# A change to a kernel

A Trainium2 kernel in raw Bass. Each change is traced through the code before it is run; then its result is given, and at the end why.

## The inputs

From the reference program:

~~~python
D_MODEL = 1024
BATCH = 1
SEQ = 512
DEPTH = 2
CHUNK = 64
N_MIXERS = 2
N_SSD_LAYERS = (DEPTH + 1) // 2
N_SWA_LAYERS = DEPTH // 2
EPS = 1e-6
D_FF = 4 * D_MODEL
SSD_HEAD_DIM = 64
SSD_INNER = (3 * D_MODEL) // 2
SSD_HEADS = SSD_INNER // SSD_HEAD_DIM
SSD_GROUPS = 4
SSD_STATE = 128
SSD_CONV = 4
SSD_GN = SSD_GROUPS * SSD_STATE
SSD_CONV_DIM = SSD_INNER + 2 * SSD_GN
SSD_IN = SSD_INNER + SSD_CONV_DIM + SSD_HEADS
SWA_HEAD_DIM = 64
SWA_Q_HEADS = D_MODEL // SWA_HEAD_DIM
SWA_KV_HEADS = 4
SWA_WINDOW = 128
SWA_WINDOW_CHUNKS = SWA_WINDOW // CHUNK
SWA_Q_WIDTH = SWA_Q_HEADS * SWA_HEAD_DIM
SWA_KV_WIDTH = SWA_KV_HEADS * SWA_HEAD_DIM
SWA_IN = SWA_Q_WIDTH + 2 * SWA_KV_WIDTH
MEM_TOKENS = 256
MEM_HEADS = 4
MEM_HEAD_DIM = 128
MEM_WIDTH = MEM_HEADS * MEM_HEAD_DIM
REL_BUCKETS = 32
REL_MAX_DIST = 128
kernel_name = "hybrid_ssd_swa_sink_memxattn_trunk"
~~~

The reference program's inputs, by name, type and shape:

~~~text
x: float32 [1, 512, 1024]
mem: float32 [1, 256, 1024]
ssd_w_in: float32 [1, 1024, 4632]
ssd_conv_w: float32 [1, 4, 2560]
ssd_conv_b: float32 [1, 2560]
ssd_dt_bias: float32 [1, 24]
ssd_A_log: float32 [1, 24]
ssd_D: float32 [1, 24]
ssd_gate_norm: float32 [1, 1536]
ssd_w_out: float32 [1, 2048, 1024]
swa_w_in: float32 [1, 1024, 2048]
swa_sinks: float32 [1, 16]
swa_w_out: float32 [1, 1536, 1024]
rel_bias: float32 [32, 16]
mem_norm: float32 [2, 1024]
w_mem_kv: float32 [2, 1024, 1024]
norm_mix_pre: float32 [2, 1024]
norm_mix_post: float32 [2, 1024]
norm_mlp_pre: float32 [2, 1024]
norm_mlp_post: float32 [2, 1024]
w_up: float32 [2, 1024, 4096]
w_down: float32 [2, 4096, 1024]
~~~

## The kernel

This version passes the check below. Parts that the changes do not touch are left out, as marked.

~~~python
import math
from contextlib import ExitStack
import numpy as np
import concourse.bass as bass
from concourse import mybir
F32 = mybir.dt.float32
F32R = mybir.dt.float32r
ALU = mybir.AluOpType
ACT = mybir.ActivationFunctionType
AX = mybir.AxisListType
P = 128
T, D, FF, M = 512, 1024, 4096, 256
KT, NT, MT = D // P, T // P, M // P
EPS = 1e-6
HD, SH, SG, SR = 64, 24, 4, 6
SI = SH * HD
# ... lines 17 to 19 left out
QH, KVH, CH = 16, 4, 64
NCH = T // CH
MH = 4
# ... lines 23 to 27 left out
B_X, N_X, G_X = 8, 8, 5
B_W0, N_W0 = 13, 13
# ... lines 30 to 39 left out
R_RAW, R_ABS, R_E, R_1E, R_LN, R_E1, R_T, R_Q, R_DT, R_DA, R_CS, R_AFT, R_TOT, R_A = range(14)
U0 = [0, 16, 24, 32, 40]
# ... lines 42 to 49 left out
def build(nc, a, out):
    ctx = ExitStack()
    with ctx:
# ... lines 53 to 58 left out
        def put(name, shape, dt=F32, off=None):
            size = int(np.prod(shape[1:])) * 4
            where = at[0] if off is None else pool + int(off * 1024)
            assert where + size <= base + ARENA, name
            if off is None:
                at[0] += (size + 31) // 32 * 32
            return nc.alloc_sbuf_tensor_at(name, shape, dt, offset=where)
# ... lines 66 to 70 left out
        memKT = [put(f"memKT{i}", [P, MH, M]) for i in range(2)]
        memV = [put(f"memV{i}", [P, MT, MH * P]) for i in range(2)]
        ident = put("ident", [P, P])
        upper = put("upper", [P, P])
        after = put("after", [P, P])
# ... lines 76 to 79 left out
        small = put("small", [P, 14, NT * SH])
# ... lines 81 to 85 left out
        rcol = put("rcol", [P, 2, NT])
        bcast = put("bcast", [P, 3, SH])
# ... lines 88 to 90 left out
        x_tok = put("x_tok", [P, NT, D], F32, 0)
# ... lines 92 to 102 left out
        sz = put("sz", [P, NT, 3, 512], F32, 0)
        sz_t = sz[:, :, :, :].rearrange("p t a n -> p t (a n)")
        xbcT = put("xbcT", [P, G_X, 4, T], F32, 24)
        xbc_t = xbcT[:, :, :, :].rearrange("p j b t -> p (j b) t")
        qmT0 = put("qmT0", [P, MH, T], F32, 24)
        mp0 = [put(f"mp0{i}", [P, 2, M], F32, 32 + 2 * i) for i in range(2)]
        mpT0 = [put(f"mpT0{i}", [P, MT, T], F32, 36 + 4 * i) for i in range(2)]
        ymhi0 = put("ymhi0", [P, MH, T], F32R, 64)
        ymlo0 = put("ymlo0", [P, MH, T], F32R, 72)
        conv = [put(f"conv{i}", [P, T], F32, 84 + 2 * i) for i in range(4)]
        tanh = [put(f"tanh{i}", [P, T], F32, 80 + 2 * i) for i in range(2)]
        dtw = put("dtw", [P, KT, SH], F32, 85)
        dthi = put("dthi", [P, KT, SH], F32R, 86)
        dtlo = put("dtlo", [P, KT, SH], F32R, 87)
        dtT = put("dtT", [SH, T], F32, 88)
        Xdt = put("Xdt", [P, SH, HD], F32, 80)
        yacc = put("yacc", [P, SH, HD], F32, 94)
        Xdec = [put(f"Xdec{i}", [P, SR, HD], F32, 100 + 1.5 * i) for i in range(2)]
        yoff = put("yoff", [P, SR, HD], F32, 103)
        ysq = put("ysq", [P, SR * HD], F32, 104.5)
# ... lines 123 to 130 stand in the diff
        outT = put("outT", [P, 2, 4, T], F32, 0)
        out_t = outT[:, :, :, :].rearrange("p j b t -> p (j b) t")
        sq = [put(f"sq{i}", [P, T], F32, 16 + 2 * i) for i in range(2)]
        ub = [put(f"ub{i}", [P, T], F32, 20 + 2 * i) for i in range(2)]
        rstd = put("rstd", [P, T], F32, 88)
        sqsum = put("sqsum", [P, T], F32, 90)
# ... lines 137 to 139 left out
        V = put("V", [P, NT, KVH * CH], F32, 8)
        V2 = put("V2", [P, NT, KVH * CH], F32, 12)
        qmT1 = put("qmT1", [P, MH, T], F32, 16)
# ... lines 143 to 146 left out
        ymhi1 = put("ymhi1", [P, MH, T], F32R, 92)
        ymlo1 = put("ymlo1", [P, MH, T], F32R, 100)
# ... lines 149 to 155 left out
        o_tok = put("o_tok", [P, NT, D], F32, 24)
        g_mem, g_mix_pre, g_mix_post, g_mlp_pre, g_mlp_post = (
            [par[:, 16 * j + 8 * i:16 * j + 8 * i + 8] for i in range(2)] for j in range(5))
        g_gate = par[:, 80:92]
        conv_w = par[:, 92:172].rearrange("p (w j b) -> p w j b", w=TAPS, b=4)
        conv_b = par[:, 172:192].rearrange("p (j b) -> p j b", b=4)
        G = [ctx.enter_context(nc.psum_tensor(f"G{i}", [P, 512], F32)) for i in range(4)]
        X = [ctx.enter_context(nc.psum_tensor(f"X{i}", [P, 512], F32)) for i in range(4)]
        Ybank, Obank, Sbank = [X[2], G[1]], [X[3], G[2]], G[0]
        raw_in = [sem(f"raw_in{i}") for i in range(2)]
        hi_done, lo_done = sem("hi_done"), sem("lo_done")
        panel_done = sem("panel_done")
# ... lines 168 to 187 left out
        z_tanh, conv_step, conv_ready, x_tanh, xbc_done = (
            sem(n) for n in ("z_tanh", "conv_step", "conv_ready", "x_tanh", "xbc_done"))
# ... lines 190 to 192 left out
        cs_mm, cs_exp = sem("cs_mm"), sem("cs_exp")
        s_tr, s_xread, s_bread, s_cb, s_cbm = (
            sem(n) for n in ("s_tr", "s_xread", "s_bread", "s_cb", "s_cbm"))
        s_in, s_seg, s_exp, s_m = sem("s_in"), sem("s_seg"), sem("s_exp"), sem("s_m")
        s_xdec, s_st, s_state, s_decayed = (
            sem(n) for n in ("s_xdec", "s_st", "s_state", "s_decayed"))
        s_off, s_y, s_yread, s_gated, s_gsq = (
            sem(n) for n in ("s_off", "s_y", "s_yread", "s_gated", "s_gsq"))
        gate_root, gate_done = sem("gate_root"), sem("gate_done")
        y_tr, y_hi, y_lo = sem("y_tr"), sem("y_hi"), sem("y_lo")
        ma_s, ma_neg, ma_exp, ma_p, ma_tr, ma_pT, ma_o, ma_hi, ma_lo = (
            sem(n) for n in ("ma_s", "ma_neg", "ma_exp", "ma_p", "ma_tr", "ma_pT", "ma_o", "ma_hi", "ma_lo"))
# ... lines 205 to 211 left out
        def group_ready(eng, n, p_end, b):
            if b < 3:
                eng.wait_ge(out_ready, 3 * n + b + 1)
            else:
                eng.wait_ge(panel_done, p_end)
        block = ctx.enter_context(nc.Block())
        @block.sync
        def _(sp):
            def load(src, blk, q):
                if not (isinstance(blk, int) and 4 * blk + q < 2):
                    sp.wait_ge(lo_done, 4 * blk + q - 1)
                sp.dma_start(raw[q % 2][:, :, :], src).then_inc(raw_in[q % 2], 16)
            def view(w, c0, groups):
                return w[:, c0:c0 + 512 * groups].rearrange("(q k p) (j n) -> q j p k n", k=2, p=P, n=512)
            sp.dma_start(mem_tok[:, :, :], a["mem"][0].rearrange("(t p) d -> p t d", p=P)).then_inc(mem_in, 16)
            v = [view(a["w_mem_kv"][i], 0, 2) for i in range(2)]
            for q in range(2):
                load(v[0][q, 0], B_MEM, q)
            sp.dma_start(x_tok[:, :, :], a["x"][0].rearrange("(t p) d -> p t d", p=P)).then_inc(x_in, 16)
            for n in range(4):
                for q in range(4):
                    if 4 * n + q >= 2:
                        load(v[n // 2][q, n % 2], B_MEM + n, q)
            v = view(a["ssd_w_in"][0], C_QM0, 1)
            for q in range(4):
                load(v[q, 0], B_Q0, q)
            v = view(a["ssd_w_in"][0], 0, G_Z)
            with sp.Fori(0, G_Z) as j:
                for q in range(4):
                    load(v[q, j], B_Z + j, q)
            v = view(a["ssd_w_in"][0], SI, G_X)
            with sp.Fori(0, G_X) as j:
# ... lines 244 to 252 stand in the diff
                for f in range(2):
                    with sp.Fori(0, 4) as j:
                        for q in range(4):
                            load(up[q, 4 * f + j], blk + 8 * f + j, q)
                    with sp.Fori(0, 2) as j:
                        for q in range(8):
                            load(down[f, q, j], blk + 8 * f + 4 + 2 * j + q // 4, q % 4)
            mlp(0, B_F0)
            v = view(a["swa_w_in"][0], QH * CH, 1)
            for q in range(4):
                load(v[q, 0], B_KV, q)
            for blk, c0 in ((B_QA, 0), (B_Q1, (QH + 2 * KVH) * CH), (B_QB, 512)):
                v = view(a["swa_w_in"][0], c0, 1)
                for q in range(4):
                    load(v[q, 0], blk, q)
            v = view(a["swa_w_out"][0], 0, 2)
            for n in range(12):
                load(v[n % 6, n // 6], B_W1 + n // 4, n % 4)
            mlp(1, B_F1)
            o = out[0].rearrange("(t p) d -> p t d", p=P)
            for x in range(KT // 2):
                cols = slice(2 * P * x, 2 * P * x + 2 * P)
                for half in range(2):
                    sp.wait_ge(o_copied[half], x + 1)
                sp.dma_start(o[:, :, cols], o_tok[:, :, cols]).then_inc(o_sent, 16)
            sp.wait_ge(o_sent, 16 * (KT // 2))
        @block.gpsimd
        def _(ps):
            ps.memset(ident[:, :], 0.0).then_inc(pool_step, 1)
            ps.memset(upper[:, :], 1.0).then_inc(pool_step, 1)
            ps.memset(after[:, :], 1.0).then_inc(pool_step, 1)
            ps.wait_ge(pool_step, 3)
            ps.affine_select(out=ident[:, :], in_=ident[:, :], compare_op=ALU.not_equal, fill=1.0,
                             base=0, pattern=[[-1, P]], channel_multiplier=1).then_inc(consts, 1)
            ps.memset(mean[:, :], 1.0 / D).then_inc(consts, 1)
            ps.affine_select(out=upper[:, :], in_=upper[:, :], compare_op=ALU.is_ge, fill=0.0,
                             base=0, pattern=[[1, P]], channel_multiplier=-1).then_inc(consts, 1)
            ps.affine_select(out=after[:, :], in_=after[:, :], compare_op=ALU.is_gt, fill=0.0,
                             base=0, pattern=[[-1, P]], channel_multiplier=1).then_inc(consts, 1)
            ps.memset(ones[:, :], 1.0).then_inc(consts, 1)
# ... lines 293 to 298 stand in the diff
                gh = slice(SR * g, SR * g + SR)
                ps.wait_ge(s_state, u - SG + 1)
                ps.wait_ge(s_off, u - SG + 1)
                ps.tensor_tensor(state[:, gh, :], state[:, gh, :],
                                 tot[:, c, gh].unsqueeze(2).to_broadcast([P, SR, HD]),
                                 ALU.mult).then_inc(s_decayed, 1)
            for c in range(NT):
                for g in range(SG):
                    u = SG * c + g
                    for r in range(2):
                        h0 = SR * g + 3 * r
                        if u >= 1:
                            ps.wait_ge(s_seg, 2 * u + r - 1)
                        ps.tensor_tensor(seg_in[r][:, :, :], upper[:, :].unsqueeze(1).to_broadcast([P, 3, P]),
                                         dA[:, c, h0:h0 + 3].unsqueeze(2).to_broadcast([P, 3, P]),
                                         ALU.mult).then_inc(s_in, 1)
                    if SG < u <= SG * (NT - 1):
                        decay(u - 1)
                    if c == NT - 1:
                        continue
                    gh = slice(SR * g, SR * g + SR)
                    ps.wait_ge(s_xread, 6 * (c + 1))
                    if u >= 2:
                        ps.wait_ge(s_st, u - 1)
                    ps.tensor_tensor(Xdec[u % 2][:, :, :], Xdt[:, gh, :],
                                     aft[:, c, gh].unsqueeze(2).to_broadcast([P, SR, HD]),
                                     ALU.mult).then_inc(s_xdec, 1)
            def add_squares(m):
                for k in range(1, KT):
                    ps.wait_ge(hsq_ready, 8 * (m - 2) + k + 1)
                    if k >= 2:
                        ps.wait_ge(hsq_added, 7 * (m - 2) + k - 1)
                    ps.tensor_tensor(sqsum[:, :], sqsum[:, :], sq[k % 2][:, :], ALU.add).then_inc(hsq_added, 1)
            add_squares(2)
            add_squares(3)
            for b in (2, 3):
                ps.wait_ge(bank_free[b], N_KV + 1)
            ps.tensor_copy(V2[0:CH, :, :], V[0:CH, :, :]).then_inc(v2_done, 1)
            ps.tensor_copy(V2[CH:P, 1:NT, :], V[CH:P, 0:NT - 1, :]).then_inc(v2_done, 1)
            add_squares(4)
        @block.scalar
        def _(act):
# ... lines 341 to 351 left out
            act.dma_start(dtw[:, :, :], a["ssd_w_in"][0][:, C_DT:C_DT + SH]
                          .rearrange("(k p) n -> p k n", p=P)).then_inc(dtw_in, 16)
            for j, name in enumerate(("ssd_dt_bias", "ssd_A_log", "ssd_D")):
                act.dma_start(bcast[:, j, :], a[name].to_broadcast([P, SH])).then_inc(bc_in, 16)
            act.dma_start(sink_row[:, :], a["swa_sinks"].to_broadcast([P, QH])).then_inc(sink_in, 16)
            def hi(blk, q):
# ... lines 358 to 360 left out
                if not (isinstance(blk, int) and blk == 0):
                    act.wait_ge(panel_done, 4 * blk + q - 3)
                act.activation(whi[q][:, :, :], raw[q % 2][:, :, :], ACT.Copy).then_inc(hi_done, 1)
# ... lines 364 to 376 left out
            def u_hi(c0, dst, bufs):
                for k in range(KT):
                    act.wait_ge(u_ready, c0 + k + 1)
                    act.activation(dst[:, k, :], bufs[k % 2][:, 0:dst.shape[2]], ACT.Copy).then_inc(uhi_ready, 1)
            def root_column(n):
                act.wait_ge(cmean_ready, n + 1)
                act.activation(rcol[:, 0, :], X[0][:, 0:NT], ACT.Sqrt, bias=eps[:, 0:1]).then_inc(croot_ready, 1)
            def root_row(m):
                root_column(2 * m - 3)
                act.wait_ge(rrow_ready, 2 * m - 2)
                act.activation(rstd[:, :], X[1][:, :], ACT.Copy).then_inc(rstd_ready, 1)
            def pre_norm(m, gain):
                for k in range(KT):
                    act.wait_ge(h_ready, 8 * m + k + 1)
                    act.activation(uhi[:, k, :], hT[:, k, :], ACT.Copy, scale=gain[:, k:k + 1]).then_inc(uhi_ready, 1)
# ... lines 392 to 399 left out
            def mem_copy(i, j):
                n = 2 * i + j
                for b in range(4):
                    group_ready(act, N_MEM + n, 4 * (B_MEM + n) + 4, b)
                    dst = memKT[i][:, b, :] if j == 0 else memV[i][:, b // 2, M * (b % 2):M * (b % 2) + M]
                    act.activation(dst, G[b][:, 0:M], ACT.Copy).then_inc(bank_free[b], 1)
# ... lines 406 to 409 left out
            act.activation(rel_t[:, :], X[3][0:QH, 256:256 + REL], ACT.Copy).then_inc(rel_sb, 1)
# ... lines 411 to 426 left out
            u_hi(U0[1], uhi, ub0)
# ... lines 428 to 430 left out
            act.activation(dthi[:, :, :], dtw[:, :, :], ACT.Copy).then_inc(dthi_done, 1)
            def memory_exp(i, mp, B, n):
# ... lines 433 to 435 left out
                for t in range(2):
                    j = 2 * n + t
                    act.activation(mp[n % 2][:, t, :], B[n % 2][:, M * t:M * t + M], ACT.Exp,
                                   bias=msum[:, 1, j:j + 1], accum_out=msum[:, 2, j:j + 1]).then_inc(ma_exp, 1)
            def memory_step(i, mp, mpT, yh, B, n):
                h, tp = divmod(n, 2)
                act.wait_ge(ma_tr, 8 * i + n + 1)
                act.activation(mpT[h % 2][:, :, 256 * tp:256 * tp + 256],
                               B[2][:, :].rearrange("p (m n) -> p m n", m=MT), ACT.Copy).then_inc(ma_pT, 1)
                if n + 1 < 2 * MH:
# ... lines 446 to 448 left out
            def memory_out(i, yh, B, h):
                act.wait_ge(ma_o, 4 * i + h + 1)
                act.activation(yh[:, h, :], B[3][:, :], ACT.Copy).then_inc(ma_hi, 1)
            ahead(B_Q0)
            for b in range(4):
                group_ready(act, N_Q0, 4 * B_Q0 + 4, b)
                act.activation(qmT0[:, b, :], G[b][:, :], ACT.Copy, scale=float(P) ** -0.5).then_inc(bank_free[b], 1)
            for j in range(G_Z):
                for q in range(4):
                    ahead(B_Z + j, (q,))
                    n = 4 * j + q - 2
                    if n == -2:
                        act.wait_ge(dt_mm, 1)
                        act.activation(dtT[:, :], X[1][0:SH, :], ACT.Copy).then_inc(dt_copied, 1)
                        act.wait_ge(bc_in, 48)
                        act.activation(small[:, R_A, 0:SH], bcast[:, 1, :], ACT.Exp).then_inc(dt_act, 1)
                        act.wait_ge(dt_dve, 2)
                        act.activation(small[:, R_E, :], small[:, R_ABS, :], ACT.Exp, scale=-1.0).then_inc(dt_act, 1)
                        act.wait_ge(dt_dve, 3)
                        act.activation(small[:, R_LN, :], small[:, R_1E, :], ACT.Ln).then_inc(dt_act, 1)
                    elif n == -1:
                        memory_exp(0, mp0, X, 0)
                    elif n < 2 * MH:
                        memory_step(0, mp0, mpT0, ymhi0, X, n)
                    elif n == 2 * MH:
                        memory_out(0, ymhi0, X, MH - 1)
                for b in range(4):
                    group_ready(act, N_Z + j, 4 * (B_Z + j) + 4, b)
# ... lines 477 to 482 stand in the diff
                    act.activation(tanh[b % 2][:, :], conv[b][:, :], ACT.Tanh).then_inc(x_tanh, 1)
            def x_group(j, before):
                for q in range(4):
                    ahead(B_X + j, (q,))
                    if before and q % 2:
                        x_tanh_pair(j - 1, q - 1)
                for b in range(4):
                    group_ready(act, N_X + j, 4 * (B_X + j) + 4, b)
                    act.activation(xbcT[:, j, b, :], G[b][:, :], ACT.Copy)
                    if before:
                        act.wait_ge(xbc_done, 4 * j + b - 3)
                    act.activation(conv[b][:, :], G[b][:, :], ACT.Identity, scale=conv_w[:, TAPS - 1, j, b:b + 1],
                                   bias=conv_b[:, j, b:b + 1]).then_inc(bank_free[b], 1)
            act.wait_ge(ma_lo, MH)
            act.wait_ge(rel_out, 16)
            x_group(0, False)
            with act.Fori(1, G_X) as j:
# ... lines 500 to 508 stand in the diff
                act.activation(ysq[:, :], sz_t[:, c, 384 * g:384 * g + 384], ACT.Square,
                               accum_out=gsum[:, 0, u:u + 1]).then_inc(s_gsq, 1)
            for c in range(NT):
                act.wait_ge(s_tr, 4 * c + 4)
                if c > 0:
                    act.wait_ge(s_st, SG * c)
                act.activation(Btok[:, :, :], G[3][:, :].rearrange("p (a n) -> p a n", a=SG),
                               ACT.Copy).then_inc(s_bread, 1)
                for g in range(SG):
# ... lines 518 to 526 stand in the diff
                            act.wait_ge(s_gsq, u - 2)
                        gate_square(u - 2)
            for u in (14, 15):
                act.wait_ge(s_gsq, u)
                gate_square(u)
            act.wait_ge(s_gsq, 16)
            act.activation(gsum[:, 1, :], gsum[:, 0, :], ACT.Sqrt, bias=eps[:, 0:1],
                           scale=SG / SI).then_inc(gate_root, 1)
            act.wait_ge(rel_out, 16)
# ... lines 536 to 544 stand in the diff
                act.activation(buf, src, ACT.Square).then_inc(psq_ready, 1)
            def out_proj(n0, blk, pan, m):
                act.activation(eps[:, 4:5], eps[:, 0:1], ACT.Sqrt)
                for j in range(2):
# ... lines 549 to 554 stand in the diff
                        act.wait_ge(bank_free[b], n0 + j + 1)
                        post_square(m, 4 * j + b, sq[b % 2][:, :], outT[:, j, b, :])
            def mlp(i, n0, blk):
                def up(f, j, first=False):
                    if first:
                        ahead(blk, (1, 2))
# ... lines 561 to 567 left out
                    def hid_hi(b):
                        act.wait_ge(hidsq_done, c + b + 1)
                        act.activation(hidhi[:, j, b, :], sq[b % 2][:, :], ACT.Copy).then_inc(hhi_done, 1)
# ... lines 571 to 578 left out
                for f in range(2):
                    with act.Fori(1 - f, 4) as j:
                        up(f, j)
                    for j in range(2):
# ... lines 583 to 585 left out
                        for b in range(4):
                            if f == 0:
                                group_ready(act, n, 4 * b0 + 8, b)
                                act.activation(outT[:, j, b, :], G[b][:, :], ACT.Copy).then_inc(bank_free[b], 1)
# ... lines 590 to 592 left out
            out_proj(N_W0, B_W0, 8, 0)
# ... lines 594 to 603 left out
            for b in (2, 3):
                group_ready(act, N_KV, 4 * B_KV + 4, b)
                for t in (2 * b - 4, 2 * b - 3):
                    va = act.activation(V[:, t, :], G[b][:, 256 * (t % 2):256 * (t % 2) + 256],
                                        ACT.Copy, scale=rcol[:, 1, t:t + 1])
                va.then_inc(bank_free[b], 1)
            def w_exp(u):
                w = P if u % NCH else CH
                act.wait_ge(a_neg, u + 1)
                act.activation(satt[:, 2, 4 * u:4 * u + 4], satt[:, 4, 4 * u:4 * u + 4], ACT.Exp).then_inc(a_exp, 1)
# ... lines 614 to 617 left out
            def w_out(u):
                hf, c = divmod(u, NCH)
                act.wait_ge(a_o, u + 1)
                act.activation(y1hi[:, 4 * hf:4 * hf + 4, CH * c:CH * c + CH],
                               X[3][:, 0:256].rearrange("p (r q) -> p r q", r=4), ACT.Copy).then_inc(a_hi, 1)
            def w_step(u):
                w = P if u % NCH else CH
                act.wait_ge(a_tr, u + 1)
                act.activation(pT[u % 2][0:w, :, :, :],
                               X[2][0:w, :].rearrange("p (r s q) -> p r s q", r=4, s=2), ACT.Copy).then_inc(a_pT, 1)
# ... lines 628 to 651 left out
            for k in range(0, KT, 2):
                act.wait_ge(o_tr, k + 1)
                act.activation(o_tok[:, :, P * k:P * k + P], G[k % 4][:, :].rearrange("p (t n) -> p t n", t=NT),
                               ACT.Copy).then_inc(o_copied[0], 1)
        @block.vector
        def _(dve):
# ... lines 658 to 692 left out
            def root_diagonal(n):
                dve.wait_ge(croot_ready, n + 1)
                link(dve.reciprocal(rcol[:, 1, :], rcol[:, 0, :]))
                dve.tensor_tensor(ub[1][:, :].rearrange("p (t n) -> p t n", t=NT),
                                  ident[:, :].unsqueeze(1).to_broadcast([P, NT, P]),
                                  rcol[:, 1, :].unsqueeze(2).to_broadcast([P, NT, P]), ALU.mult).then_inc(diag_ready, 1)
            def post_norm(m, gain, gain_pre=None, blk=None):
                def u_lo(k):
                    dve.wait_ge(uhi_ready, U0[m + 2] + k + 1)
# ... lines 702 to 787 left out
            def memory_lo(i, yh, yl, B, h):
                dve.wait_ge(ma_hi, 4 * i + h + 1)
                dve.tensor_tensor(yl[:, h, :], B[3][:, :], yh[:, h, :].bitcast(F32), ALU.subtract).then_inc(ma_lo, 1)
            def memory_step(i, mp, yh, yl, B, n):
                h, tp = divmod(n, 2)
                j = 2 * n
                dve.wait_ge(ma_exp, 16 * i + 2 * n + 2)
# ... lines 795 to 797 left out
                if n + 1 < 2 * MH:
# ... lines 799 to 802 left out
            for j in range(G_Z):
                for q in range(4):
# ... lines 805 to 810 left out
                    elif n < 2 * MH:
                        memory_step(0, mp0, ymhi0, ymlo0, X, n)
                    elif n == 2 * MH:
                        memory_lo(0, ymhi0, ymlo0, X, MH - 1)
# ... lines 815 to 818 left out
            def convolve_pair(g, b0):
                for b in (b0, b0 + 1):
                    dve.wait_ge(bank_free[b], N_X + g + 1)
# ... lines 822 to 829 left out
            def silu_pair(g, b0):
                for b in (b0, b0 + 1):
                    dve.wait_ge(x_tanh, 4 * g + b + 1)
                    dve.scalar_tensor_tensor(out=xbcT[:, g, b, :], in0=tanh[b % 2][:, :], scalar=1.0,
                                             in1=conv[b][:, :], op0=ALU.add, op1=ALU.mult).then_inc(xbc_done, 1)
            ahead(B_X)
            with dve.Fori(1, G_X) as j:
                for q in range(4):
                    ahead(B_X + j, (q,))
# ... lines 839 to 841 left out
                        silu_pair(j - 1, q - 1)
            for b in (0, 2):
                convolve_pair(G_X - 1, b)
                silu_pair(G_X - 1, b)
            cs, dt = by_tile(R_CS), by_tile(R_DT)
            def masked(u):
# ... lines 848 to 856 stand in the diff
                gh = slice(SR * g, SR * g + SR)
                if c > 0:
                    dve.wait_ge(s_off, u - SG + 1)
                    dve.tensor_tensor(yoff[:, :, :], Obank[g % 2][:, 0:384].rearrange("p (h d) -> p h d", d=HD),
                                      cs[:, c, gh].unsqueeze(2).to_broadcast([P, SR, HD]), ALU.mult)
                dve.wait_ge(s_y, u + 1)
                dve.tensor_tensor(yacc[:, gh, :], Ybank[g % 2][:, 0:384].rearrange("p (h d) -> p h d", d=HD),
                                  yacc[:, gh, :], ALU.add).then_inc(s_yread, 1)
                dve.wait_ge(s_yread, u + 1)
                if c > 0:
                    link(dve.tensor_tensor(yacc[:, gh, :], yacc[:, gh, :], yoff[:, :, :], ALU.add))
                zv = sz_t[:, c, 384 * g:384 * g + 384]
                dve.scalar_tensor_tensor(out=zv, in0=yacc[:, gh, :].rearrange("p h d -> p (h d)"), scalar=0.5,
                                         in1=zv, op0=ALU.mult, op1=ALU.mult).then_inc(s_gated, 1)
                if c < NT - 1:
                    dve.wait_ge(s_st, u + 1)
                    new = Sbank[:, 0:384].rearrange("p (h d) -> p h d", d=HD)
                    if c == 0:
                        dve.tensor_copy(state[:, gh, :], new).then_inc(s_state, 1)
                    else:
# ... lines 877 to 882 stand in the diff
                    dve.wait_ge(s_xdec, SG * c)
                    dve.wait_ge(s_gated, SG * c)
                for j in range(3):
                    dve.wait_ge(s_tr, 4 * c + j + 1)
                    hs = slice(8 * j, 8 * j + 8)
                    xv = G[j][:, :].rearrange("p (h d) -> p h d", d=HD)
                    dve.tensor_tensor(Xdt[:, hs, :], xv, dt[:, c, hs].unsqueeze(2).to_broadcast([P, 8, HD]),
                                      ALU.mult).then_inc(s_xread, 1)
                    dve.tensor_tensor(yacc[:, hs, :], xv, bcast[:, 2, hs].unsqueeze(2).to_broadcast([P, 8, HD]),
# ... lines 892 to 894 left out
                dve.tensor_tensor(CBm[:, :, :], G[3][:, :].rearrange("p (g l) -> p g l", g=SG),
                                  upper[:, :].unsqueeze(1).to_broadcast([P, SG, P]), ALU.mult).then_inc(s_cbm, 1)
                dve.wait_ge(s_cbm, c + 1)
                masked(SG * c)
                for g in range(1, SG):
                    masked(SG * c + g)
                    finish(SG * c + g - 1)
# ... lines 902 to 914 stand in the diff
                for j in range(2):
# ... lines 916 to 921 stand in the diff
                def up(f, j, first=False):
                    if first:
                        ahead(blk, (1, 2))
                        pre_root(2 * i + 2)
                        dve.wait_ge(rstd_ready, 2 * i + 1)
                    else:
# ... lines 928 to 945 left out
                for f in range(2):
                    with dve.Fori(1 - f, 4) as j:
# ... lines 948 to 961 left out
            out_proj(B_W0, 8, 0)
# ... lines 963 to 1054 left out
            for k in range(1, KT, 2):
                dve.wait_ge(o_tr, k + 1)
                dve.tensor_copy(o_tok[:, :, P * k:P * k + P],
                                G[k % 4][:, :].rearrange("p (t n) -> p t n", t=NT)).then_inc(o_copied[1], 1)
        @block.tensor
        def _(pe):
            def gemm(n, blk, panels, form, x_wait, q0=0, after_bank=None):
                for q in range(panels):
                    s = (q0 + q) % 4
                    pe.wait_ge(lo_done, 4 * blk + q0 + q + 1)
                    x_wait(2 * q)
                    x_wait(2 * q + 1)
                    for b in range(4):
                        if q == 0 and not (isinstance(n, int) and n == 0):
                            pe.wait_ge(bank_free[b], n)
                        for k in range(2):
                            kt = 2 * q + k
                            todo = form(b, s, k, kt)
                            for x, (o, st, mv, fresh) in enumerate(todo):
                                mm = pe.matmul(o, st, mv, start=(kt == 0 and fresh),
                                               stop=(q == panels - 1 and k == 1), skip_group_check=True)
                        if b == 3:
                            mm.then_inc(panel_done, 1)
                        elif q == panels - 1:
                            mm.then_inc(out_ready, 1)
                        if after_bank is not None:
                            after_bank(q, b)
            def weights_still(x_of):
                def form(b, s, k, kt):
                    xh, xl = x_of(kt)
                    cols = slice(P * b, P * b + P)
                    o = G[b][:, 0:xh.shape[1]]
                    return [(o, whi[s][:, k, cols], xh, True), (o, whi[s][:, k, cols], xl, False),
                            (o, wlo[s][:, k, cols], xh, False)]
                return form
# ... lines 1090 to 1115 left out
            def u_of(kt):
                return uhi[:, kt, :], ulo[:, kt, :]
            def u_wait(c0):
                return lambda kt: pe.wait_ge(ulo_ready, c0 + kt + 1)
# ... lines 1120 to 1126 left out
            def mean_column(n):
                for t in range(NT):
                    mm = pe.matmul(X[0][:, t:t + 1], sqsum[:, P * t:P * t + P], mean[:, 0:1], start=True, stop=True)
                mm.then_inc(cmean_ready, 1)
# ... lines 1131 to 1139 left out
            def pre_mean(m):
                def after_bank(q, b):
# ... lines 1142 to 1150 left out
            pe.transpose(X[3][:, 0:92], par_rows[0:92, 0, :], ident[0:92, 0:92]).then_inc(par_tr, 1)
            pe.transpose(X[3][:, 128:228], par_rows[0:100, 1, :], ident[0:100, 0:100]).then_inc(par_tr, 1)
# ... lines 1153 to 1156 left out
            for j in range(4):
                for x in range(4):
                    k, t = 2 * j + x // 2, x % 2
                    tr = pe.transpose(G[j][:, P * x:P * x + P], mem_tok[:, t, P * k:P * k + P], ident[:, :])
                tr.then_inc(tr_ready, 1)
            mean_square(0, sq0, M)
            gemm(N_MEM, B_MEM, 4, weights_still(lambda kt: (mhi[0][:, kt, :], mlo[0][:, kt, :])), u_wait(0))
            pe.wait_ge(x_in, 16)
            for k in range(KT):
# ... lines 1166 to 1169 left out
                for t in range(NT):
                    tr = pe.transpose(X[1 + k % 3][:, P * t:P * t + P], x_tok[:, t, P * k:P * k + P], ident[:, :])
                tr.then_inc(tr_ready, 1)
            mean_square(1, sq0, T)
            gemm(N_MEM + 1, B_MEM + 1, 4, x_still_mem(mhi[0], mlo[0]), u_wait(0))
            gemm(N_MEM + 2, B_MEM + 2, 4, weights_still(lambda kt: (mhi[1][:, kt, :], mlo[1][:, kt, :])), u_wait(8))
            gemm(N_MEM + 3, B_MEM + 3, 4, x_still_mem(mhi[1], mlo[1]), u_wait(8))
            def memory_scores(i, q, B, n):
                h, tp = divmod(n, 2)
                if n >= 2:
                    pe.wait_ge(ma_exp, 16 * i + 2 * n - 2)
                for t in range(2):
                    rows = slice(P * (2 * tp + t), P * (2 * tp + t) + P)
                    mm = pe.matmul(B[tp][:, M * t:M * t + M], q[:, h, rows], memKT[i][:, h, :],
                                   start=True, stop=True)
                mm.then_inc(ma_s, 1)
            def memory_values(i, mpT, B, h):
                pe.wait_ge(ma_pT, 8 * i + 2 * h + 2)
                if 4 * i + h >= 1:
                    pe.wait_ge(ma_lo, 4 * i + h)
                for mt in range(MT):
                    mm = pe.matmul(B[3][:, :], memV[i][:, mt, P * h:P * h + P], mpT[h % 2][:, mt, :],
                                   start=(mt == 0), stop=(mt == MT - 1))
                mm.then_inc(ma_o, 1)
            def memory_step(i, mp, mpT, q, B, n):
                h, tp = divmod(n, 2)
                if n + 1 < 2 * MH:
# ... lines 1197 to 1200 left out
                for mt in range(MT):
                    for t in range(2):
                        tr = pe.transpose(B[2][:, 256 * mt + P * t:256 * mt + P * t + P],
                                          mp[tp][:, t, P * mt:P * mt + P], ident[:, :])
                tr.then_inc(ma_tr, 1)
                if tp == 0 and h >= 1:
                    memory_values(i, mpT, B, h - 1)
            gemm(N_Q0, B_Q0, 4, weights_still(u_of), u_wait(U0[1]))
            pe.wait_ge(dtlo_done, 1)
            pe.wait_ge(h_ready, 16)
            for k in range(KT):
                for x, (st, mv) in enumerate(((dthi, uhi), (dthi, ulo), (dtlo, uhi))):
                    mm = pe.matmul(X[1][0:SH, :], st[:, k, :], mv[:, k, :],
                                   start=(k == 0 and x == 0), stop=(k == KT - 1 and x == 2))
            mm.then_inc(dt_mm, 1)
            def z_behind(j):
                def after_bank(q, b):
                    n = 4 * j + q - 2
                    if n == -2 and b == 1:
                        pe.wait_ge(dt_copied, 1)
                        for t in range(NT):
                            tr = pe.transpose(X[1][:, SH * t:SH * t + SH], dtT[:, P * t:P * t + P],
                                              ident[0:SH, 0:SH])
                        tr.then_inc(dt_tr, 1)
# ... lines 1225 to 1227 left out
                        pe.wait_ge(dt_dve, 1)
                        memory_scores(0, qmT0, X, 0)
                    elif 0 <= n < 2 * MH and b == 1:
                        memory_step(0, mp0, mpT0, qmT0, X, n)
                    elif n == 2 * MH and b == 1:
                        memory_values(0, mpT0, X, MH - 1)
# ... lines 1234 to 1246 stand in the diff
                    if u >= 1:
                        pe.wait_ge(s_exp, 2 * u + r - 1)
                    pe.matmul(X[r][:, 0:384], after[:, :], seg_in[r][:, :, :].rearrange("p a n -> p (a n)"),
                              start=True, stop=True).then_inc(s_seg, 1)
            def unit(u):
                c, g = divmod(u, SG)
                chunk = slice(P * c, P * c + P)
                gh = slice(SR * g, SR * g + SR)
                if c < NT - 1:
                    pe.wait_ge(s_xdec, u + 1)
                    if u >= 1:
                        pe.wait_ge(s_state, u)
                    pe.matmul(Sbank[:, 0:384], Btok[:, g, :], Xdec[u % 2][:, :, :].rearrange("p h d -> p (h d)"),
                              start=True, stop=True).then_inc(s_st, 1)
                if u >= 2:
                    pe.wait_ge(s_yread, u - 1)
                if c > 0:
                    pe.wait_ge(s_state, u - SG + 1)
                    pe.matmul(Obank[g % 2][:, 0:384], xbc_t[:, 16 + g, chunk],
                              state[:, gh, :].rearrange("p h d -> p (h d)"), start=True, stop=True).then_inc(s_off, 1)
                for r in range(2):
# ... lines 1268 to 1277 stand in the diff
                for j in range(4):
                    if c == 0:
                        pe.wait_ge(bank_free[j], N_X + G_X)
                    elif j == 0:
                        pe.wait_ge(s_state, SG * c)
                        pe.wait_ge(s_yread, SG * c)
                        pe.wait_ge(s_cbm, c)
                    for x in range(4):
                        ct = 4 * j + x
                        tr = pe.transpose(G[j][:, P * x:P * x + P], xbc_t[:, ct, chunk], ident[:, :])
# ... lines 1288 to 1293 stand in the diff
                mm.then_inc(s_cb, 1)
                pe.wait_ge(s_xread, 6 * (c + 1))
                for g in range(SG):
# ... lines 1297 to 1328 stand in the diff
                for f in range(2):
                    if f == 0:
                        gemm(n0, blk, 4, weights_still(u_of), u_wait(U0[2 * i + 2]), after_bank=pre_mean(2 * i + 2))
                    with pe.Fori(1 - f, 4) as j:
                        gemm(n0 + 6 * f + j, blk + 8 * f + j, 4, weights_still(u_of), u_wait(U0[2 * i + 2]))
                    with pe.Fori(0, 2) as j:
                        gemm(n0 + 6 * f + 4 + j, blk + 8 * f + 4 + 2 * j, 8, weights_still(hid_of),
# ... lines 1336 to 1339 left out
            gemm(N_KV, B_KV, 4, keys_values, u_wait(U0[3]), after_bank=pre_mean(3))
            gemm(N_QA, B_QA, 4, weights_still(u_of), u_wait(U0[3]))
            def w_scores(u):
                hf, c = divmod(u, NCH)
# ... lines 1344 to 1346 left out
                for r in range(4):
# ... lines 1348 to 1353 left out
                    for to, n, keys in parts:
                        mm = pe.matmul(X[u % 2][:, P * r + to:P * r + to + n], st, kT[:, kv, keys],
                                       start=True, stop=True)
                mm.then_inc(a_s, 1)
            def w_values(u):
                hf, c = divmod(u, NCH)
# ... lines 1360 to 1364 left out
                for g in range(2):
                    kv = 2 * hf + g
                    for s in range(2):
                        mm = pe.matmul(X[3][CH * s:CH * s + CH, P * g:P * g + P],
                                       vals[0:w, c // 2, CH * kv:CH * kv + CH],
                                       pT[u % 2][0:w, 2 * g:2 * g + 2, s, :], start=True, stop=True)
                mm.then_inc(a_o, 1)
            def w_transposes(u):
# ... lines 1373 to 1376 left out
                for r in range(4):
                    tr = pe.transpose(X[2][0:w, P * r:P * r + P], sc[u % 2][:, r, 0:w], ident[:, :])
                tr.then_inc(a_tr, 1)
            def behind(u0):
                def after_bank(q, b):
# ... lines 1382 to 1396 left out
            gemm(N_Q1, B_Q1, 4, weights_still(u_of), u_wait(U0[3]), after_bank=behind(-1))
            gemm(N_QB, B_QB, 4, weights_still(u_of), u_wait(U0[3]), after_bank=behind(3))
# ... lines 1399 to 1412 left out
            pe.wait_ge(ma_lo, 2 * MH)
# ... lines 1414 to 1417 left out
            def y1_wait(kt):
                if kt < 8:
                    pe.wait_ge(a_lo, 2 * NCH)
                else:
                    pe.wait_ge(ma_lo, 4 + kt - 7)
            for j in range(2):
                gemm(N_W1 + j, B_W1 + j, 6, weights_still(y1_of), y1_wait, q0=2 * j)
# ... lines 1425 to 1427 left out
            for k in range(KT):
# ... lines 1429 to 1431 left out
                for t in range(NT):
                    tr = pe.transpose(G[k % 4][:, P * t:P * t + P], hT[:, k, P * t:P * t + P], ident[:, :])
                tr.then_inc(o_tr, 1)
# ... lines 1435 to 1450 left out
~~~

## The check

Each version is built for the chip and then run in the instruction-level simulator with its race detector on. The run must end, and the outputs must be finite and agree with the reference within bounds. A version can fail by a data race, a semaphore race, a deadlock, NaN or inf, wrong values, a read of memory that it has not written, or a refusal by the build. The simulator fills memory that was never written with NaN and refuses most reads of bytes that still belong to an earlier tile.

## Change 1, to the kernel above

~~~diff
--- before.py
+++ after.py
@@ -123,8 +123,8 @@
         state = put("state", [P, SH, HD], F32, 106)
         Btok = put("Btok", [P, SG, P], F32, 112)
         CBm = put("CBm", [P, SG, P], F32, 114)
-        Eseg = [put(f"Eseg{i}", [P, 3, P], F32, 116 + 1.5 * i) for i in range(2)]
-        Mseg = [put(f"Mseg{i}", [P, 3, P], F32, 119 + 1.5 * i) for i in range(2)]
+        Eseg = [put(f"Eseg{i}", [P, 3, P], F32, (86, 87.5, 116, 117.5)[i]) for i in range(4)]
+        Mseg = [put(f"Mseg{i}", [P, 3, P], F32, (89, 90.5, 119, 120.5)[i]) for i in range(4)]
         seg_in = [put(f"seg_in{i}", [P, 3, P], F32, 122 + 1.5 * i) for i in range(2)]
         y0hi = put("y0hi", [P, 12, T], F32R, 24)
         y0lo = put("y0lo", [P, 12, T], F32R, 94)
@@ -244,9 +244,9 @@
                 for q in range(4):
                     load(v[q, j], B_X + j, q)
             v = view(a["ssd_w_out"][0], 0, 2)
-            with sp.Fori(0, 2) as j:
+            for j in range(2):
                 for q in range(8):
-                    load(v[q, j], B_W0 + 2 * j + q // 4, q % 4)
+                    load(v[(q + 6) % 8, j], B_W0 + 2 * j + q // 4, q % 4)
             def mlp(i, blk):
                 up = view(a["w_up"][i], 0, 8)
                 down = a["w_down"][i].rearrange("(f q k p) (j n) -> f q j p k n", f=2, q=8, k=2, n=512)
@@ -293,6 +293,7 @@
             ps.wait_ge(consts, 5)
             ps.wait_ge(dt_dve, 12)
             ps.wait_ge(cs_exp, 1)
+            ps.wait_ge(panel_done, 4 * (B_X + G_X))
             dA, aft, tot = (small[:, r, :].rearrange("p (t h) -> p t h", t=NT) for r in (R_DA, R_AFT, R_TOT))
             def decay(u):
                 c, g = divmod(u, SG)
@@ -477,6 +478,9 @@
                     if b >= 2 or j >= 1:
                         act.wait_ge(bank_free[(b + 2) % 4], N_Z + j + b // 2)
                     act.activation(tanh[b % 2][:, :], G[b][:, :], ACT.Tanh, scale=0.5).then_inc(z_tanh, 1)
+            act.wait_ge(cs_mm, 3)
+            act.activation(small[:, R_CS:R_TOT + 1, :],
+                           X[1][:, 0:3 * NT * SH].rearrange("p (a n) -> p a n", a=3), ACT.Exp).then_inc(cs_exp, 1)
             def x_tanh_pair(g, b0):
                 for b in (b0, b0 + 1):
                     act.wait_ge(conv_ready, 4 * g + b + 1)
@@ -500,9 +504,6 @@
                 x_group(j, True)
             x_tanh_pair(G_X - 1, 0)
             x_tanh_pair(G_X - 1, 2)
-            act.wait_ge(cs_mm, 3)
-            act.activation(small[:, R_CS:R_TOT + 1, :],
-                           X[1][:, 0:3 * NT * SH].rearrange("p (a n) -> p a n", a=3), ACT.Exp).then_inc(cs_exp, 1)
             def gate_square(u):
                 c, g = divmod(u, SG)
                 act.wait_ge(s_gated, u + 1)
@@ -518,9 +519,12 @@
                     u = SG * c + g
                     for r in range(2):
                         act.wait_ge(s_seg, 2 * u + r + 1)
-                        if u >= 1:
-                            act.wait_ge(s_m, 2 * u + r - 1)
-                        act.activation(Eseg[r][:, :, :], X[r][:, 0:384].rearrange("p (a n) -> p a n", a=3),
+                        e = 2 * (u % 2) + r
+                        if u == 0:
+                            act.wait_ge(xbc_done, 20)
+                        if u >= 2:
+                            act.wait_ge(s_m, 2 * u + r - 3)
+                        act.activation(Eseg[e][:, :, :], X[r][:, 0:384].rearrange("p (a n) -> p a n", a=3),
                                        ACT.Exp).then_inc(s_exp, 1)
                     if u >= 2:
                         if u >= 3:
@@ -536,9 +540,9 @@
             rowsv = skew[:, CH - 1:CH - 1 + CH * (REL - 1)].rearrange("(r s) (q n) -> s q r n", s=2, n=REL - 1)
             for s in range(2):
                 act.dma_start(bias[CH * s:CH * s + CH, :, :], rowsv[s][:, :, 0:P]).then_inc(bias_in, 16)
-            for f in range(12):
+            def y0_hi(f):
                 act.wait_ge(y_tr, f + 1)
-                act.activation(y0hi[:, f, :], X[f % 2][:, :], ACT.Copy, scale=g_gate[:, f:f + 1]).then_inc(y_hi, 1)
+                act.activation(y0hi[:, f, :], X[f % 4][:, :], ACT.Copy, scale=g_gate[:, f:f + 1]).then_inc(y_hi, 1)
             def post_square(m, k, buf, src):
                 if k >= 2:
                     act.wait_ge(psq_added, 8 * m + k - 1)
@@ -549,6 +553,9 @@
                     for q in range(pan):
                         x = pan * j + q
                         ahead(blk + x // 4, (x % 4,))
+                        if m == 0 and j == 0 and q < 6:
+                            y0_hi(2 * q)
+                            y0_hi(2 * q + 1)
                     for b in range(4):
                         group_ready(act, n0 + j, 4 * blk + pan * (j + 1), b)
                         act.activation(outT[:, j, b, :], G[b][:, :], ACT.Copy).then_inc(bank_free[b], 1)
@@ -848,9 +855,10 @@
                 g = u % SG
                 for r in range(2):
                     dve.wait_ge(s_exp, 2 * u + r + 1)
-                    if u >= 1:
-                        dve.wait_ge(s_y, u)
-                    dve.tensor_tensor(Mseg[r][:, :, :], Eseg[r][:, :, :],
+                    e = 2 * (u % 2) + r
+                    if u >= 2:
+                        dve.wait_ge(s_y, u - 1)
+                    dve.tensor_tensor(Mseg[e][:, :, :], Eseg[e][:, :, :],
                                       CBm[:, g:g + 1, :].to_broadcast([P, 3, P]), ALU.mult).then_inc(s_m, 1)
             def finish(u):
                 c, g = divmod(u, SG)
@@ -877,6 +885,7 @@
                         dve.wait_ge(s_decayed, u - SG + 1)
                         dve.tensor_tensor(state[:, gh, :], new, state[:, gh, :], ALU.add).then_inc(s_state, 1)
             dve.wait_ge(cs_exp, 1)
+            dve.wait_ge(xbc_done, 20)
             for c in range(NT):
                 if c > 0:
                     dve.wait_ge(s_y, SG * c)
@@ -902,13 +911,13 @@
                 finish(SG * c + SG - 1)
             dve.wait_ge(gate_root, 1)
             link(dve.reciprocal(gsum[:, 1, :], gsum[:, 1, :]))
-            for u in range(4 * SG):
-                c, g = divmod(u, SG)
+            for g, c in np.ndindex(SG, NT):
+                u = SG * c + g
                 zv = sz_t[:, c, 384 * g:384 * g + 384]
                 dve.tensor_scalar(zv, zv, gsum[:, 1, u:u + 1], None, ALU.mult).then_inc(gate_done, 1)
-            for f in range(12):
+            def y0_lo(f):
                 dve.wait_ge(y_hi, f + 1)
-                dve.scalar_tensor_tensor(out=y0lo[:, f, :], in0=X[f % 2][:, :], scalar=g_gate[:, f:f + 1],
+                dve.scalar_tensor_tensor(out=y0lo[:, f, :], in0=X[f % 4][:, :], scalar=g_gate[:, f:f + 1],
                                          in1=y0hi[:, f, :].bitcast(F32), op0=ALU.mult,
                                          op1=ALU.subtract).then_inc(y_lo, 1)
             def out_proj(blk, pan, m):
@@ -916,6 +925,9 @@
                     for q in range(pan):
                         x = pan * j + q
                         ahead(blk + x // 4, (x % 4,))
+                        if m == 0 and j == 0 and q < 6:
+                            y0_lo(2 * q)
+                            y0_lo(2 * q + 1)
                     for b in range(4):
                         post_add(m, 4 * j + b)
             def mlp(i, n0, blk):
@@ -1234,13 +1246,14 @@
                 return after_bank
             for j in range(G_Z):
                 gemm(N_Z + j, B_Z + j, 4, x_still(uhi, ulo), u_wait(U0[1]), after_bank=z_behind(j))
-            with pe.Fori(0, G_X) as j:
-                gemm(N_X + j, B_X + j, 4, weights_still(u_of), u_wait(U0[1]))
             pe.wait_ge(consts, 5)
             pe.wait_ge(dt_dve, 12)
+            pe.wait_ge(ma_exp, 4 * MH)
             for x, st in enumerate((upper, after, ones)):
                 pe.matmul(X[1][:, NT * SH * x:NT * SH * (x + 1)], st[:, :], small[:, R_DA, :],
                           start=True, stop=True).then_inc(cs_mm, 1)
+            with pe.Fori(0, G_X) as j:
+                gemm(N_X + j, B_X + j, 4, weights_still(u_of), u_wait(U0[1]))
             def segments(u):
                 for r in range(2):
                     pe.wait_ge(s_in, 2 * u + r + 1)
@@ -1268,10 +1281,10 @@
                     pe.wait_ge(s_m, 2 * u + r + 1)
                     for x in range(3):
                         h = 3 * r + x
-                        mm = pe.matmul(Ybank[g % 2][:, HD * h:HD * h + HD], Mseg[r][:, x, :], Xdt[:, SR * g + h, :],
+                        mm = pe.matmul(Ybank[g % 2][:, HD * h:HD * h + HD], Mseg[2 * (u % 2) + r][:, x, :], Xdt[:, SR * g + h, :],
                                        start=True, stop=True)
                 mm.then_inc(s_y, 1)
-            pe.wait_ge(xbc_done, 20)
+            pe.wait_ge(xbc_done, 16)
             pe.wait_ge(cs_exp, 1)
             for c in range(NT):
                 chunk = slice(P * c, P * c + P)
@@ -1288,6 +1301,7 @@
                     tr.then_inc(s_tr, 1)
                 segments(SG * c)
                 pe.wait_ge(s_bread, c + 1)
+                pe.wait_ge(xbc_done, 20)
                 for g in range(SG):
                     mm = pe.matmul(G[3][:, P * g:P * g + P], xbc_t[:, 12 + g, chunk], xbc_t[:, 16 + g, chunk],
                                    start=True, stop=True)
@@ -1297,32 +1311,33 @@
                     if g + 1 < SG:
                         segments(SG * c + g + 1)
                     unit(SG * c + g)
-            pe.wait_ge(s_exp, 32)
-            pe.wait_ge(s_yread, 16)
-            for f in range(12):
+            def y0_tile(f):
                 if f == 0:
-                    pe.wait_ge(gate_done, 16)
-                    pe.wait_ge(ma_exp, 16)
-                if f >= 2:
-                    pe.wait_ge(y_lo, f - 1)
+                    pe.wait_ge(s_exp, 32)
+                pe.wait_ge(gate_done, 4 * (f // 3) + 4)
+                if f >= 4:
+                    pe.wait_ge(y_lo, f - 3)
                 for t in range(NT):
-                    tr = pe.transpose(X[f % 2][:, P * t:P * t + P], sz_t[:, t, P * f:P * f + P], ident[:, :])
+                    tr = pe.transpose(X[f % 4][:, P * t:P * t + P], sz_t[:, t, P * f:P * f + P], ident[:, :])
                 tr.then_inc(y_tr, 1)
             def y0_of(kt):
-                if kt < 12:
-                    return y0hi[:, kt, :], y0lo[:, kt, :]
-                return ymhi0[:, kt - 12, :], ymlo0[:, kt - 12, :]
+                if kt < 4:
+                    return ymhi0[:, kt, :], ymlo0[:, kt, :]
+                return y0hi[:, kt - 4, :], y0lo[:, kt - 4, :]
             def y0_wait(kt):
-                if kt < 12:
-                    pe.wait_ge(y_lo, kt + 1)
+                if kt < 4:
+                    pe.wait_ge(ma_lo, kt + 1)
                 else:
-                    pe.wait_ge(ma_lo, kt - 11)
+                    pe.wait_ge(y_lo, kt - 3)
+            def y0_behind(q, b):
+                if q < 6 and b >= 2:
+                    y0_tile(2 * q + b - 2)
+            pe.wait_ge(s_yread, 16)
+            pe.wait_ge(s_state, 12)
+            pe.wait_ge(s_cbm, 4)
             for j in range(2):
-                if j == 0:
-                    pe.wait_ge(s_yread, 16)
-                    pe.wait_ge(s_state, 12)
-                    pe.wait_ge(s_cbm, 4)
-                gemm(N_W0 + j, B_W0 + 2 * j, 8, weights_still(y0_of), y0_wait)
+                gemm(N_W0 + j, B_W0 + 2 * j, 8, weights_still(y0_of), y0_wait,
+                     after_bank=y0_behind if j == 0 else None)
             def mlp(i, n0, blk):
                 def hid_of(kt):
                     return hidhi[:, kt // 4, kt % 4, :], hidlo[:, kt // 4, kt % 4, :]
~~~

### Trace

1. The hunks in order.
- Eseg and Mseg go from two buffers to four. New places are 86, 87.5 (Eseg) and 89, 90.5 (Mseg) in the pool; 116 to 122 stay.
- SP's `ssd_w_out` loads are unrolled and rotated, `v[(q + 6) % 8, j]`.
- Pool gains `panel_done >= 4 * (B_X + G_X)`.
- ACT's exponential of X[1] into `small[R_CS:R_TOT + 1]` moves ahead of the x groups.
- ACT's Eseg index becomes `2 * (u % 2) + r`, with new `xbc_done` and `s_m` waits.
- ACT's y0_hi becomes a function over X[f % 4], called inside out_proj.
- DVE gets the Mseg index and `s_y` wait, an own `xbc_done >= 20` wait, gating in group-major order, and y0_lo as a function inside out_proj.
- PE's cumulative-sum matmuls move before the X gemms with `ma_exp >= 16`; `xbc_done` is split into 16 and 20; y0 transposes run behind the first output gemm; `y0_of` puts memory first.

2. New bytes. Each Eseg or Mseg is 3*128*4 = 1536 bytes, so 86–89 and 89–92 are filled exactly. Xdt is 24*64*4 = 6 KiB, 80–86, and yacc starts at 94. The printed overlays are conv[1..3] (86–92), dthi, dtlo, dtT, and later rstd (88–90) and sqsum (90–92). Could ACT write Eseg[0] while conv is live? At u = 0 ACT does `act.wait_ge(xbc_done, 20)`, and xbc_done counts 5 groups of 4 silu ops, each the last reader of its conv. DVE writes Mseg[0] after its own `dve.wait_ge(xbc_done, 20)`; the tanh reads of conv precede silu through x_tanh. dthi, dtlo and dtT were consumed before dt_dve 12. Closed by those two waits.

3. Rotation of four buffers. Unit u, half r reuses the buffer of unit u-2. Its DVE read is s_m number 2(u-2)+r+1 = 2u+r-3, the count waited for. At u = 2, r = 0 it is 1; at u = 15, r = 1 it is 28. Mseg of u-2 was read by PE before s_y = u-1, which is `dve.wait_ge(s_y, u - 1)`. PE reads `Mseg[2 * (u % 2) + r]` after s_m 2u+r+1. For u = 1, Eseg[2] at 116 is first written after s_seg, which PE raises after the X gemms. These counts are exact.

4. Moved cumulative sums. X[1] last held memory scores and dt transposes. Scores are read by ACT, two ma_exp for each of 8 steps, so 16 = 4 * MH. The last step, n = 7, lies at j = 2, q = 1 of z, ahead of the new spot. The dt transposes are covered by dt_dve 12. ACT waits cs_mm 3 after the z loop and before any x `ahead`; PE needs nothing from the x panels to reach it. Could dt_dve 12 come only after DVE's `ahead(B_X)`, closing a cycle? The DVE chain lies in left-out lines; the printed ACT side feeds it wholly at n == -2 through dt_act 3, so nothing printed makes it late. After cs_mm only segments write X[1], and PE waits `cs_exp >= 1` first. X gemms use G only.

5. What cs_exp used to imply. It formerly came after all X gemms and x tanh work. Pool's first write is seg_in at 122; its new wait is 4 * 13 = 52, the end of the last X panel, so bytes read by those gemms are done. Pool's Xdec waits s_xread. DVE writes Xdt over tanh and conv[0] after xbc_done 20; that also implies bank_free[3] of the last group, hence panel_done 52. `small` rows R_CS to R_TOT are read by DVE and Pool behind cs_exp. Nothing is left exposed.

6. PE starts at xbc_done 16. Transposes for c = 0 read ct 0 to 15, which is groups 0 to 3. DVE produces silu in order, so 16 means exactly those groups; group 4 (C) is read only by `xbc_t[:, 16 + g, chunk]`, after the new 20. G banks at c = 0 wait `bank_free[j]` N_X + G_X = 13, ACT's last read. ACT reaches `s_tr` after x_tanh_pair(4, 2), so ACT, DVE and PE form no cycle.

7. Weight order. Panel q = 0, 1 loads rows of panels 6, 7, which are contraction tiles 12 to 15, the memory heads. q = 2 loads panel 0. `y0_of(kt)` gives ymhi0[kt] for kt < 4, otherwise y0hi[kt - 4]: panel 2 has kt 4, 5, so y0 tiles 0, 1. This matches. Slots and block numbers 13 to 16 are unchanged.

8. Transposes behind the gemm. Panel q issues tiles 2q and 2q+1 after banks 2 and 3, q = 0..5, so 12 tiles. Panel 2 waits y_lo 1 and 2, from tiles issued in panel 0. Tile 4 (X[0] again) waits y_lo 1; panel 7 waits y_lo 11 and 12, from tiles of panel 5. ACT and DVE call the pair 2q, 2q+1 after `ahead` of panel q. Does `ahead` block? `hi` waits panel_done 4*blk+q-3, the panel four earlier. The lead inside `ahead` is left out, but even a lead of four would need only panel q done. That needs y_lo 2q-2, given by step q-2, and panel_done rises before the bank-3 tile. No cycle appears.

9. X banks. X[0] and X[1] were read by ACT: s_exp 32 at f = 0. X[2] is Ybank[0] and X[3] is Obank[0]; `s_yread >= 16` stands before the gemm, and the Obank read by finish(14) precedes it on DVE, a strict FIFO per the Trainium skill's PSUM page. Tile f+4 waits y_lo f+1, so ACT's and DVE's reads of that bank are over, and no engine shares a bank with PE's write. The gemm accumulates in G, so no transpose clears its bits. G is released by s_yread 16, s_state 12 (units 0 to 11) and s_cbm 4.

10. Gating order. `np.ndindex(SG, NT)` gives four chunks per group. Tile f has columns 128f onward in group f // 3, and needs 4*(f//3)+4 increments: f = 0 needs 4, f = 5 needs 8, f = 11 needs 16. It reads all four chunks of that group and no other.

11. Lifetimes in the output phase. outT (0–16) lies over sz (0–24). ACT writes outT after out_ready in panel 7; the last tile is in panel 5, and the skill's TensorE page states matmuls complete in program order. y0hi (24–48) lies over xbcT, whose PE reads precede y_tr. y0lo (94–118) lies over yacc, Xdec, yoff, ysq, state, Btok, CBm and Eseg[2..3]; those uses end before gate_root. Pool's last decay is number 8, awaited in finish(11). ymhi0 and ymlo0 (64–80) are untouched.

12. Weighing. No certain fault was found. The riskiest new access is Eseg/Mseg at 86–92 over conv, closed by the two `xbc_done >= 20` waits. Next is the interleaved y0 chain, closed by its two-panel distance. Residual doubt rests on left-out lines (`ahead`, the dt chain). The forecast is that the version passes.

Verdict before the run: it passes the check (chance of passing: 87 in 100).

### Result

The version passed the check.

## Why change 1 passed

A near version failed with a data race:

~~~text
RaceCondition: Single-core race (core 0)
READ(ulo_79) without proper synchronization with prior op WRITE(seg_in0_132) which is Pool instruction #14, but this READ is only synchronized with Pool instructions through #13.
Prior Instruction I-940 :  PL TensorTensor wait:S[cs_exp]>=1 out=[dt.float32@seg_in0_132_set:[[384, 128], [1, 384]]] in=[dt.float32@upper_65_set:[[128, 128], [0, 3], [1, 128]], dt.float32@small_70_set+864:[[1344, 128], [1, 3], [0, 128]]] op=AluOpType.mult  update:S[s_in]++1
[cut]
~~~

From that version to this one:

~~~diff
--- before.py
+++ after.py
@@ -245,5 +245,5 @@
                     load(v[q, j], B_X + j, q)
             v = view(a["ssd_w_out"][0], 0, 2)
-            with sp.Fori(0, 2) as j:
+            for j in range(2):
                 for q in range(8):
                     load(v[(q + 6) % 8, j], B_W0 + 2 * j + q // 4, q % 4)
@@ -294,4 +294,5 @@
             ps.wait_ge(dt_dve, 12)
             ps.wait_ge(cs_exp, 1)
+            ps.wait_ge(panel_done, 4 * (B_X + G_X))
             dA, aft, tot = (small[:, r, :].rearrange("p (t h) -> p t h", t=NT) for r in (R_DA, R_AFT, R_TOT))
             def decay(u):
@@ -520,4 +521,6 @@
                         act.wait_ge(s_seg, 2 * u + r + 1)
                         e = 2 * (u % 2) + r
+                        if u == 0:
+                            act.wait_ge(xbc_done, 20)
                         if u >= 2:
                             act.wait_ge(s_m, 2 * u + r - 3)
@@ -883,4 +886,5 @@
                         dve.tensor_tensor(state[:, gh, :], new, state[:, gh, :], ALU.add).then_inc(s_state, 1)
             dve.wait_ge(cs_exp, 1)
+            dve.wait_ge(xbc_done, 20)
             for c in range(NT):
                 if c > 0:
~~~

The place most easily broken is Pool's first write of `seg_in[0]`. The near version's message names that write, released by `wait:S[cs_exp]>=1`, against a READ of `ulo`. The printed `ulo` readers that can still be running at that point are PE's X gemms, through `u_of`. The placement of `ulo` is not printed, but the message shows that it shares bytes with `seg_in0`.

In the kernel before the change, PE issued the three `cs_mm` matmuls after the `G_X` gemms, and ACT raised `cs_exp` after `x_tanh_pair(G_X - 1, 2)`. So `cs_exp` implied that those reads were over. Change 1 moves both ahead of the X groups, and `cs_exp` no longer says that the X gemms' reads of `ulo` are over.

The passing version adds `ps.wait_ge(panel_done, 4 * (B_X + G_X))`, which is 4 * 13 = 52. The last X gemm has block 12 and four panels, so its final bank-3 matmul raises `panel_done` to 52. The Trainium skill's TensorE page has matmuls complete in program order, so all earlier reads are over as well. The deciding rule, from the message, is that a write over bytes another engine reads must be ordered with that read; the code supplies the count.

On a chip. No chip run of this version is shown, and a pass in the simulator leaves that open.

The trace in hindsight. The forecast was right. Step 5 decided it: it asked what `cs_exp` "used to imply" and closed Pool's `seg_in` write with the new wait at 52, the line whose absence matches the near version's race. It said only "bytes read by those gemms", without naming `ulo`, whose placement is left out. Step 12 ranked another overlay as the riskiest; the one run that failed was at step 5's place.

No step's conclusion proved false here; step 4's "only segments write X[1]" is too wide, since `y0_tile` writes X[1] later, behind the waits of step 9. Steps 4 and 8 rested partly on left-out lines, the dt chain and `ahead`, as did step 2 on the consumers behind `dt_dve`. The pass settles for the simulator that no cycle arises there.

To carry over. When a semaphore's increment is moved earlier, list every wait on it and ask which finished reads it also stood for; each overlay that relied on them needs a wait, new or already there, that implies the last reader is done.
